# Placement of the convolution layer-norm steps in the pipelined prompt-attention loop

A Trainium2 kernel in raw Bass, reviewed for correctness before it was run.

## The reference

~~~python
import jax, jax.numpy as jnp
from jax import lax
import numpy as np
D_MODEL = 1024
BATCH = 1
SEQ = 1024
DEPTH = 1
DEC_BATCH = 8
DEC_SEQ = 8
PAST_LEN = 1024
PAGE_SIZE = 128
C_CONV = D_MODEL // 2
HEAD_DIM = 64
N_HEADS = D_MODEL // (2 * HEAD_DIM)
N_KV_HEADS = N_HEADS // 2
GROUP = N_HEADS // N_KV_HEADS
N_IDX_HEADS = 16
IDX_DIM = 64
TOPK_MAX = 256
Q_BLOCK = 128
CONV_WIDTH = 31
ROPE_THETA = 500000.0
ROPE_FRACTION = 4
D_MIX = C_CONV + N_HEADS * HEAD_DIM
D_FF = -(-(8 * D_MODEL) // (3 * 256)) * 256
IN_SPLIT_SIZES = (C_CONV, C_CONV, N_HEADS * HEAD_DIM, N_KV_HEADS * HEAD_DIM,
                  N_KV_HEADS * HEAD_DIM, N_IDX_HEADS * IDX_DIM, IDX_DIM)
D_IN = sum(IN_SPLIT_SIZES) + N_IDX_HEADS
kernel_name = 'hymba_conformer_dsa_decoder_step'
def rms_norm(x, g, eps=1e-6):
    xf = x.astype(jnp.float32)
    y = xf * lax.rsqrt(jnp.mean(xf * xf, axis=-1, keepdims=True) + eps)
    return (y * g.astype(jnp.float32)).astype(x.dtype)
def layer_norm(x, g, b, eps=1e-5):
    xf = x.astype(jnp.float32)
    mu = jnp.mean(xf, axis=-1, keepdims=True)
    xc = xf - mu
    y = xc * lax.rsqrt(jnp.mean(xc * xc, axis=-1, keepdims=True) + eps)
    return (y * g.astype(jnp.float32) + b.astype(jnp.float32)).astype(x.dtype)
def rope_partial(x, pos):
    rd = x.shape[-1] // ROPE_FRACTION
    half = rd // 2
    inv_freq = ROPE_THETA ** (-jnp.arange(half, dtype=jnp.float32) / half)
    ang = pos.astype(jnp.float32)[:, None] * inv_freq[None, :]
    cos = jnp.cos(ang)[:, None, :]
    sin = jnp.sin(ang)[:, None, :]
    xr = x[..., :rd].astype(jnp.float32)
    x1, x2 = xr[..., :half], xr[..., half:]
    rot = jnp.concatenate([x1 * cos - x2 * sin, x2 * cos + x1 * sin], axis=-1)
    return jnp.concatenate([rot.astype(x.dtype), x[..., rd:]], axis=-1)
def mixer_inputs(x, pos, norm_g, w_in, q_norm_g, k_norm_g):
    B, T, _ = x.shape
    h = rms_norm(x, norm_g)
    z = jnp.einsum('btd,de->bte', h, w_in)
    offs = np.cumsum(IN_SPLIT_SIZES).tolist()
    u_val, u_gate, q, k, v, qi, ki, wi = jnp.split(z, offs, axis=-1)
    u = u_val * jax.nn.sigmoid(u_gate)
    q = rope_partial(rms_norm(q.reshape(B, T, N_HEADS, HEAD_DIM), q_norm_g), pos)
    k = rope_partial(rms_norm(k.reshape(B, T, N_KV_HEADS, HEAD_DIM), k_norm_g), pos)
    v = v.reshape(B, T, N_KV_HEADS, HEAD_DIM)
    qi = rope_partial(qi.reshape(B, T, N_IDX_HEADS, IDX_DIM), pos)
    ki = rope_partial(ki[:, :, None, :], pos)[:, :, 0, :]
    wi = wi * ((N_IDX_HEADS * IDX_DIM) ** -0.5)
    return u, q, k, v, qi, ki, wi
def conv_mixer(u, past_u, dw_w, dw_b, ln_g, ln_b):
    full = jnp.concatenate([past_u, u], axis=1)
    y = lax.conv_general_dilated(full, dw_w[:, None, :], window_strides=(1,), padding='VALID',
                                 dimension_numbers=('NWC', 'WIO', 'NWC'),
                                 feature_group_count=C_CONV) + dw_b
    y = jax.nn.silu(layer_norm(y, ln_g, ln_b))
    return y, full[:, -(CONV_WIDTH - 1):]
def indexer_topk(qi, wi, ki, q_pos, topk):
    s = jnp.einsum('bthd,bsd->bths', qi.astype(jnp.float32), ki.astype(jnp.float32))
    score = jnp.einsum('bths,bth->bts', jax.nn.relu(s), wi.astype(jnp.float32))
    key_pos = jnp.arange(ki.shape[1], dtype=jnp.int32)
    causal = key_pos[None, :] <= q_pos[:, None]
    score = jnp.where(causal[None], score, -jnp.inf)
    _, sel = lax.top_k(score, topk)
    valid = sel <= q_pos[None, :, None]
    return sel, valid
def sparse_attend(q, k_sel, v_sel, valid):
    B, T = q.shape[:2]
    qg = q.reshape(B, T, N_KV_HEADS, GROUP, HEAD_DIM).astype(jnp.float32)
    s = jnp.einsum('btgrd,btkgd->btgrk', qg, k_sel.astype(jnp.float32)) * (HEAD_DIM ** -0.5)
    s = jnp.where(valid[:, :, None, None, :], s, -jnp.inf)
    p = jax.nn.softmax(s, axis=-1)
    o = jnp.einsum('btgrk,btkgd->btgrd', p, v_sel.astype(jnp.float32))
    return o.reshape(B, T, N_HEADS * HEAD_DIM).astype(q.dtype)
def prompt_attention(q, k, v, qi, wi, ki, topk):
    B, S = q.shape[:2]
    nb = S // Q_BLOCK
    bidx = jnp.arange(B)[:, None, None]
    def to_blocks(a):
        return jnp.moveaxis(a.reshape(B, nb, Q_BLOCK, *a.shape[2:]), 1, 0)
    def one_block(args):
        qb, qib, wib, pos_b = args
        sel, valid = indexer_topk(qib, wib, ki, pos_b, topk)
        return sparse_attend(qb, k[bidx, sel], v[bidx, sel], valid)
    pos = jnp.arange(S, dtype=jnp.int32).reshape(nb, Q_BLOCK)
    out = lax.map(one_block, (to_blocks(q), to_blocks(qi), to_blocks(wi), pos))
    return jnp.moveaxis(out, 0, 1).reshape(B, S, N_HEADS * HEAD_DIM)
def sample_attention(layer, q, k_new, v_new, qi, wi, ki_new, q_pos,
                     cache_k, cache_v, cache_idx_k, page_table, topk):
    DB, T = q.shape[:2]
    past = page_table.shape[1] * PAGE_SIZE
    bidx = jnp.arange(DB)[:, None, None]
    ki_past = cache_idx_k[layer, page_table].reshape(DB, past, IDX_DIM)
    ki_all = jnp.concatenate([ki_past, ki_new.astype(ki_past.dtype)], axis=1)
    sel, valid = indexer_topk(qi, wi, ki_all, q_pos, topk)
    in_past = (sel < past)[..., None, None]
    sp = jnp.minimum(sel, past - 1)
    phys = page_table[bidx, sp // PAGE_SIZE]
    off = sp % PAGE_SIZE
    sn = jnp.clip(sel - past, 0, T - 1)
    k_sel = jnp.where(in_past, cache_k[layer, phys, off], k_new[bidx, sn])
    v_sel = jnp.where(in_past, cache_v[layer, phys, off], v_new[bidx, sn])
    return sparse_attend(q, k_sel, v_sel, valid)
def merge_and_ffn(x, conv_out, attn_out, w_out, ffn_norm_g, w_gate, w_up, w_down):
    mix = jnp.concatenate([conv_out, attn_out.astype(conv_out.dtype)], axis=-1)
    x = x + jnp.einsum('bte,ed->btd', mix, w_out)
    h = rms_norm(x, ffn_norm_g)
    f = jax.nn.silu(jnp.einsum('btd,df->btf', h, w_gate)) * jnp.einsum('btd,df->btf', h, w_up)
    return x + jnp.einsum('btf,fd->btd', f, w_down)
def setup_inputs(seed: int = 0) -> dict:
    key = jax.random.key(seed)
    ks = jax.random.split(key, 24)
    f32 = jnp.float32
    n_pages = PAST_LEN // PAGE_SIZE
    n_used = DEC_BATCH * n_pages
    n_pool = n_used + n_used // 4
    def nrm(k, shape, scale=1.0):
        return jax.random.normal(k, shape, f32) * scale
    page_table = jax.random.permutation(ks[0], n_pool)[:n_used].reshape(DEC_BATCH, n_pages).astype(jnp.int32)
    return {
        'x_prompt': nrm(ks[1], (BATCH, SEQ, D_MODEL)),
        'x_sample': nrm(ks[2], (DEC_BATCH, DEC_SEQ, D_MODEL)),
        'cache_k': nrm(ks[3], (DEPTH, n_pool, PAGE_SIZE, N_KV_HEADS, HEAD_DIM)),
        'cache_v': nrm(ks[4], (DEPTH, n_pool, PAGE_SIZE, N_KV_HEADS, HEAD_DIM)),
        'cache_idx_k': nrm(ks[5], (DEPTH, n_pool, PAGE_SIZE, IDX_DIM)),
        'state_conv': nrm(ks[6], (DEPTH, DEC_BATCH, CONV_WIDTH - 1, C_CONV), 0.5),
        'page_table': page_table,
        'attn_norm_g': 1.0 + nrm(ks[7], (DEPTH, D_MODEL), 0.1),
        'w_in': nrm(ks[8], (DEPTH, D_MODEL, D_IN), D_MODEL ** -0.5),
        'q_norm_g': 1.0 + nrm(ks[9], (DEPTH, HEAD_DIM), 0.1),
        'k_norm_g': 1.0 + nrm(ks[10], (DEPTH, HEAD_DIM), 0.1),
        'conv_dw_w': nrm(ks[11], (DEPTH, CONV_WIDTH, C_CONV), CONV_WIDTH ** -0.5),
        'conv_dw_b': nrm(ks[12], (DEPTH, C_CONV), 0.01),
        'conv_ln_g': 1.0 + nrm(ks[13], (DEPTH, C_CONV), 0.1),
        'conv_ln_b': nrm(ks[14], (DEPTH, C_CONV), 0.01),
        'w_out': nrm(ks[15], (DEPTH, D_MIX, D_MODEL), D_MIX ** -0.5),
        'ffn_norm_g': 1.0 + nrm(ks[16], (DEPTH, D_MODEL), 0.1),
        'w_gate': nrm(ks[17], (DEPTH, D_MODEL, D_FF), D_MODEL ** -0.5),
        'w_up': nrm(ks[18], (DEPTH, D_MODEL, D_FF), D_MODEL ** -0.5),
        'w_down': nrm(ks[19], (DEPTH, D_FF, D_MODEL), D_FF ** -0.5),
    }
def reference(x_prompt, x_sample, cache_k, cache_v, cache_idx_k, state_conv, page_table,
              attn_norm_g, w_in, q_norm_g, k_norm_g, conv_dw_w, conv_dw_b, conv_ln_g, conv_ln_b,
              w_out, ffn_norm_g, w_gate, w_up, w_down):
    B, S = x_prompt.shape[:2]
    DB, T = x_sample.shape[:2]
    past = page_table.shape[1] * PAGE_SIZE
    topk_p = min(TOPK_MAX, S // 4)
    topk_s = min(TOPK_MAX, (past + T) // 4)
    pos_p = jnp.arange(S, dtype=jnp.int32)
    pos_s = past + jnp.arange(T, dtype=jnp.int32)
    xp, xs = x_prompt, x_sample
    kp_l, vp_l, ip_l, cp_l, ks_l, vs_l, is_l, cs_l = [], [], [], [], [], [], [], []
    for l in range(DEPTH):
        u, q, k, v, qi, ki, wi = mixer_inputs(xp, pos_p, attn_norm_g[l], w_in[l], q_norm_g[l], k_norm_g[l])
        zero_buf = jnp.zeros((B, CONV_WIDTH - 1, C_CONV), u.dtype)
        conv_out, conv_state = conv_mixer(u, zero_buf, conv_dw_w[l], conv_dw_b[l], conv_ln_g[l], conv_ln_b[l])
        attn_out = prompt_attention(q, k, v, qi, wi, ki, topk_p)
        xp = merge_and_ffn(xp, conv_out, attn_out, w_out[l], ffn_norm_g[l], w_gate[l], w_up[l], w_down[l])
        kp_l.append(k); vp_l.append(v); ip_l.append(ki); cp_l.append(conv_state)
        u, q, k, v, qi, ki, wi = mixer_inputs(xs, pos_s, attn_norm_g[l], w_in[l], q_norm_g[l], k_norm_g[l])
        conv_out, conv_state = conv_mixer(u, state_conv[l].astype(u.dtype), conv_dw_w[l], conv_dw_b[l],
                                          conv_ln_g[l], conv_ln_b[l])
        attn_out = sample_attention(l, q, k, v, qi, wi, ki, pos_s, cache_k, cache_v, cache_idx_k,
                                    page_table, topk_s)
        xs = merge_and_ffn(xs, conv_out, attn_out, w_out[l], ffn_norm_g[l], w_gate[l], w_up[l], w_down[l])
        ks_l.append(k); vs_l.append(v); is_l.append(ki); cs_l.append(conv_state)
    return (xp, xs,
            jnp.stack(kp_l), jnp.stack(vp_l), jnp.stack(ip_l), jnp.stack(cp_l),
            jnp.stack(ks_l), jnp.stack(vs_l), jnp.stack(is_l), jnp.stack(cs_l))
_drawn_inputs = setup_inputs
def setup_inputs(seed=0):
    import zlib
    import numpy as np
    out = dict(_drawn_inputs(seed))
    spreads = {}
    factors = {'q_norm_g': 5.734, 'conv_dw_b': 6.399, 'conv_ln_b': 8.0}
    for name, (base, spread) in spreads.items():
        noise = np.random.default_rng([zlib.crc32(name.encode()), seed]).standard_normal(out[name].shape)
        drawn = base * np.exp(spread * noise) if base else spread * noise
        out[name] = __import__('jax').numpy.asarray(drawn.astype(out[name].dtype))
    for name, factor in factors.items():
        out[name] = (out[name] * factor).astype(out[name].dtype)
    return out
~~~

## The kernel before

This version passed the check below.

Parts that the change does not touch are left out, as marked.

~~~python
from contextlib import ExitStack
import numpy as np
import concourse.bass as bass
from concourse import mybir
F32 = mybir.dt.float32
F32R = mybir.dt.float32r
BF16 = mybir.dt.bfloat16
I32 = mybir.dt.int32
ALU = mybir.AluOpType
ACT = mybir.ActivationFunctionType
AX_X = mybir.AxisListType.X
P = 128
D = 1024
S = 1024
NS, TS = 8, 8
PAST, PAGE = 1024, 128
NPG = PAST // PAGE
C = 512
NH, NKV, HD = 8, 4, 64
NI, ID = 16, 64
TOPK = 256
W = 31
F = 2816
KT = D // P
CT = C // P
SR = NS * TS
ROWS = S + SR
NT = S // P + 1
SAMPLE = NT - 1
SKEYS = PAST + TS
FIRST = TOPK // P
NSEL = S // P - FIRST
U_VAL, U_GATE, Q_AT, KV_AT = 0, C, 2 * C, 2 * C + NH * HD
QI_AT = KV_AT + 2 * NKV * HD
KI_AT = QI_AT + NI * ID
KIW = ID + NI
FAR = -2.0e38
TAKEN = -3.0e38
DROP = -1.0e30
RMS_EPS, LN_EPS = 1e-6, 1e-5
RAW, SLOTS = 2, 6
N_KIW, N_U, N_QI, N_KV, N_Q, N_OUT, N_FFN = 0, 1, 9, 17, 21, 25, 33
FG = F // P // 2
BLOCKS = [(0, 384), (384, 768), (768, ROWS)]
ALL = [SAMPLE] + list(range(S // P))
SEL = [SAMPLE] + list(range(FIRST, S // P))
TILES = ALL[1:] + [SAMPLE]
CHUNKS = [[], SEL, SEL, ALL, TILES]
BASE = [sum(len(c) for c in CHUNKS[:i]) for i in range(6)]
NB = len(BLOCKS)
HALF, BLK = ROWS // 2, ROWS // 4
QUARTERS = [(j * BLK, (j + 1) * BLK) for j in range(4)]
SIDE_BY_SIDE = 4
OUT_ORDER = [(m, *BLOCKS[j]) for m, j in [(0, 0), (0, 1), (1, 0), (1, 1), (2, 0), (2, 1), (0, 2), (1, 2), (2, 2)]]
OUT_ORDER += [(3, *BLOCKS[j]) for j in range(NB)]
OUT_ORDER += [(m, *b) for b in QUARTERS for m in range(SIDE_BY_SIDE, KT)]
NOUT = len(OUT_ORDER)
BANKS_OUT, SUMS_BANK = 7, 7
def out_last(m):
    return max(s for s in range(NOUT) if OUT_ORDER[s][0] == m) + 1
def quarter_done(b):
    return NOUT - 4 * (3 - b) - 1
ROW_TILES = [(0, 96), (96, 192), (192, BLK)]
PASSES = 2
NPAIR = PASSES * FG
NOPS, RING, ND = 14, 7, 4
HIGHS = NOPS + ND
KI_LOWS = 4
RING_AT = (6, 7, 8, 9, 10, 11, 5)
DOWN_RAW = 4
X_BANK, Y_BANK, Z_BANK = (0, 1), (2, 3), (4, 5)
B11, T1, T2, T3, B21, B22, T4 = range(7)
STEP_B = (B11, T2, T3, T4, B21, T1, B22)
STEP_BANK = (X_BANK, Y_BANK, Z_BANK, X_BANK, Y_BANK, Z_BANK, X_BANK)
B_AT = {B11: (0, 0), B22: (4, 0), T2: (0, BLK), T3: (4, BLK), T4: (0, HALF), B21: (0, HALF + BLK), T1: (4, HALF)}
RAW_BEFORE = 16 * len(range(0, N_FFN, RAW))
MADE = ({"E11": 1, "E21": 2, "E12": 3, "E22": 4, T1: 5, T2: 6, T3: 7, T4: 8},
        {"E11": 1, "E21": 2, "E12": 3, "E22": 4, T3: 5, T2: 6, T4: 7, T1: 8})
MADE_FROM = {B11: "E11", B21: "E21", B22: "E22"}
B_HI_ORDER = (B11, T2, T3, B21, T4, T1, B22)
B_LO_ORDER = STEP_B
DOWN_BANK = (6, 7, 2, 3, 6, 7, 2, 3, 6, 7, 4, 5, 6, 7, 4, 5)
SUM21, SUM11, SUM22, SUM12 = range(1, 5)
GATE_DONE = {SUM21: 5, SUM11: 7, SUM22: 10, SUM12: 13}
UP_DONE = {SUM21: 6, SUM11: 8, SUM22: 12, SUM12: 14}
def high_made(i, opening):
    if opening:
        return i + 1 if i < 11 else i + 3
    return i + 1 if i < 7 else i + 3 if i < 11 else i + 5
def down_high_made(d, opening):
    if opening:
        return 12 + d if d < 2 else 15 + d
    return 8 + d if d < 2 else 12 + d
SCALED = (FG - 3, FG - 2)
COUNT_ACT = (2, 4)
COUNT_DVE = tuple(k for k in range(NSEL) if k not in COUNT_ACT)
HALVINGS = 11
TAPS = 4
TAP_GROUPS = [(w, min(w + TAPS, W)) for w in range(0, W, TAPS)]
NEW_TAP_STEPS = CT * 4 * len(TAP_GROUPS)
JOIN = 5
ROUNDS = HALVINGS + JOIN
SAMPLE_RELUS = {0: (3,), 1: (4, 5), 2: (6,), 3: (7,)}
CONV_HEADS = 45
LN_AT = (46, 49, 50, 54, 56, 58)
U_TAPS = (0, 13, 28, 43, 47)
QI_TAPS = {0: 54, 2: 68, 7: 76, 9: 86}
EARLY, LATE = 3, 2
def tap_order():
    left = [[(ct, j) for j in range(W)] for ct in range(CT)]
    order = []
    for first, last, known in [(0, U_TAPS[1], 1), (U_TAPS[1], QI_TAPS[9], EARLY), (QI_TAPS[9], CT * W, CT)]:
        while len(order) < last:
            chains = [c for c in left[:known] if c][:2]
            for c in chains[:last - len(order)]:
                order.append(c.pop(0))
    return order
TAP_ORDER = tap_order()
TAP_AT = {tap: q for q, tap in enumerate(TAP_ORDER)}
assert all(TAP_AT[ct, 0] >= U_TAPS[ct] for ct in range(CT))
def taps_through(ct):
    return max(q for q, tap in enumerate(TAP_ORDER) if tap[0] == ct and q < QI_TAPS[9]) + 1
SAMPLE_AT = (8, 24, 40, 56)
LOWS_AT = (7, 6, 6, 6, 7, 7, 7, 7, 7)
VALUES_AT = (16, 32, 47, 63)
SROWS = NKV // 2 * TS * 2
NORMS = ALL[1:-1] + [SAMPLE, S // P - 1]
LATE_QUERY = NT - 2
QUERY_ORDER = [0, SAMPLE] + list(range(1, S // P))
def rows_of(t):
    return SR if t == SAMPLE else P
def cols_of(t):
    return slice(t * P, t * P + rows_of(t))
def acc_at(t):
    return sum((j + 1) * P for j in range(FIRST, t))
def added(n):
    return n // NI * (NI + 1) + n % NI + 1
def dve_parts(n):
    return max(0, n + 1 - 4 * NH)
def mask_at(t):
    return sum((j + 1) * P for j in range(t))
K_ID, K_TRI, K_COS, K_SIN = 0, P, 2 * P, 2 * P + NT * 16
K_M = K_SIN + NT * 16
K_E = K_M + SR
K_NEW = K_E + P
K_GQ = K_NEW + TS
K_GK = K_GQ + HD
K_CW = K_GK + HD
K_CB = K_CW + CT * W
K_LG = K_CB + CT
K_LB = K_LG + CT
K_IOTA = K_LB + CT
K_FEW = K_IOTA + 8
K_GQC = K_FEW + NSEL + 1
K_GF = K_GQC + 1
K_GA = K_GF + KT
K_HALF = K_GA + KT
K_END = K_HALF + HALVINGS
ROT = 16
def shape_constants():
    f = np.zeros((P, K_END), np.float32)
    f[:, K_ID:K_ID + P] = np.eye(P)
    after = np.arange(P)[None, :] > np.arange(P)[:, None]
    f[:, K_TRI:K_TRI + P] = np.where(after, FAR, 0.0)
    half = HD // 8
    inv = (500000.0 ** (-np.arange(half, dtype=np.float32) / half)).astype(np.float32)
    pos = np.arange(S, dtype=np.float32).reshape(S // P, P).T
    pos = np.concatenate([pos, np.zeros((P, 1), np.float32)], 1)
    pos[:SR, SAMPLE] = PAST + np.arange(SR) % TS
    ang = (pos[:, :, None] * inv).astype(np.float32).astype(np.float64)
    cos, sin = np.cos(ang), np.sin(ang)
    f[:, K_COS:K_SIN] = np.concatenate([cos, cos], 2).reshape(P, -1)
    f[:, K_SIN:K_M] = np.concatenate([-sin, sin], 2).reshape(P, -1)
    r, c = np.arange(P)[:, None], np.arange(SR)[None, :]
    f[:, K_M:K_M + SR] = r % TS == c % TS
    f[:NI, K_E:K_E + P] = np.arange(NI)[:, None] == np.arange(P)[None, :] // TS
    f[:, K_IOTA:K_FEW] = np.arange(8)
    f[:, K_HALF:K_END] = 0.5 ** np.arange(1, HALVINGS + 1)
    for k in range(NSEL + 1):
        keys = SKEYS if k == NSEL else (FIRST + k + 1) * P
        f[:, K_FEW + k] = keys - TOPK if k in COUNT_DVE else keys - 2 * TOPK
    f[:SR, K_NEW:K_NEW + TS] = np.where(np.arange(TS)[None, :] > np.arange(SR)[:, None] % TS, FAR, 0.0)
    b = np.zeros((P, P + NS * SR + SR), np.float32)
    b[:, 0:P] = np.where(after, DROP, 0.0)
    bt, s, gt = np.arange(SR)[:, None, None], np.arange(NS)[None, :, None], np.arange(SR)[None, None, :]
    b[:SR, P:P + NS * SR] = ((bt // TS == s) & (bt % TS == gt % TS)).reshape(SR, -1)
    b[:SR, P + NS * SR:] = np.where(np.arange(SR)[:, None] // TS == np.arange(SR)[None, :] // TS, 0.0, DROP)
    return f, b
def decoder_program(nc, A, O):
    ctx = ExitStack()
    with ctx:
        def sb(name, shape, dt=F32):
            return ctx.enter_context(nc.sbuf_tensor(name, shape, dt))
        def sem(name):
            return ctx.enter_context(nc.semaphore(name))
        t_base = (nc.sbuf_base + 31) // 32 * 32
        hi_t = sb("hi_t", [P, KT, ROWS], F32R)
        lo_t = sb("lo_t", [P, KT, ROWS], F32R)
        w_base = (nc.sbuf_base + 31) // 32 * 32
        w_hi = sb("w_hi", [P, SLOTS, D], F32R)
        w_lo = sb("w_lo", [P, SLOTS, D], F32R)
        w_raw = sb("w_raw", [P, RAW, D])
        kf = sb("kf", [P, K_END])
        kb = sb("kb", [P, P + NS * SR + SR], BF16)
        ident_r = sb("ident_r", [P, P], F32R)
        half_neg = sb("half_neg", [P, 4 * NT])
        rs = sb("rs", [P, NT])
        rs1 = sb("rs1", [P, 12])
        rt = sb("rt", [P, 2, SAMPLE * 16])
        wi_tok = sb("wi_tok", [P, NT, NI])
        wts = sb("wts", [NI, SR])
        kin_t = sb("kin_t", [P, SR])
        m8 = sb("m8", [P, 8])
        ones = sb("ones", [P, P])
        stat = sb("stat", [P, 2, 16])
        sst = sb("sst", [P, 4])
        rinv = sb("rinv", [P, 8])
        lnr = sb("lnr", [P, NT])
        pages = sb("pages", [1, NS * NPG], I32)
        s_lo = sb("s_lo", [P, NSEL + 1])
        s_hi = sb("s_hi", [P, NSEL + 1])
        s_mid = sb("s_mid", [P, NSEL + 1])
        s_cnt = sb("s_cnt", [P, NSEL + 1])
        s_few = sb("s_few", [P, NSEL + 1])
        s_up = sb("s_up", [P, NSEL + 1])
        s_add = sb("s_add", [P, NSEL + 1])
        s_m8 = sb("s_m8", [P, NSEL + 1, 8])
        s_eq = sb("s_eq", [P, 2, NSEL + 1, 8])
        s_thr = sb("s_thr", [P, 2, NSEL + 1])
        s_bad = sb("s_bad", [P, 1])
        s_row = sb("s_row", [1, P + 1])
        s_flag = sb("s_flag", [1, 1], I32)
        hk = sb("hk", [P, 2, NT * NKV])
        arena = (nc.sbuf_base + 31) // 32 * 32
        room = nc.sbuf_usable_end - arena
        def at(name, off, shape, dt=F32):
            return nc.alloc_sbuf_tensor_at(name, shape, dt, offset=arena + off)
        def at_w(name, off, shape, dt=F32):
            return nc.alloc_sbuf_tensor_at(name, shape, dt, offset=w_base + off)
        xt = at("xt", 0, [P, KT, ROWS])
        sq = [[at("sq0", 34816, [P, KT // 2, 384]), at("sq1h", 55296, [P, KT // 2, 384])],
              [at("sq0_b", 40960, [P, KT // 2, 384]), at("sq1h_b", 64512, [P, KT // 2, 384])]]
        diag = at("diag", 61440, [P, 3, P])
        qi_tok = at("qi_tok", 0, [P, NSEL + 1, D])
        kiw_t = at("kiw_t", 50944, [KIW, ROWS])
        qs_t = [at("qs_t0", 28672, [P, NI, P], F32R), at_w("qs_t1", 4096, [P, NI, P], F32R)]
        ki_hh = at_w("ki_hh", 0, [P, S], F32R)
        ki_ll = at_w("ki_ll", (2 * SLOTS - 1) * D * 4, [P, S], F32R)
        qs_tok = at_w("qs_tok", (SLOTS - 1) * D * 4, [P, NI, 2 * ID], F32R)
        acc = at("acc", 40960, [P, acc_at(S // P)])
        sacc = at("sacc", 57856, [SR, SKEYS])
        w_all = at("w_all", 71200, [P, NS, SR])
        rl = at("rl", 61984, [P, 2, S])
        rl_new = at("rl_new", 70176, [P, SR])
        rl3 = [rl[:, 0, :], rl[:, 1, :], at_w("rl_2", 12288, [P, S])]
        kiw = at("kiw", 71200, [P, NT, KIW])
        kis_t = [at(f"kis_t{i}", 4096 * i, [P, PAST]) for i in range(NS // 2)]
        qis_t = at("qis_t", 4096 * NSEL, [P, NS, NI, TS])
        mneg = at("mneg", 0, [P, mask_at(S // P)], BF16)
        smneg = at("smneg", 9216, [SR, SKEYS], BF16)
        v_tok = at("v_tok", 11296, [P, NT, NKV * HD])
        mcnt = at("mcnt", 28672, [P, mask_at(S // P)], BF16)
        smcnt = at("smcnt", 37888, [SR, SKEYS], BF16)
        s_w = at("s_w", 40064, [P, ROUNDS, NSEL + 1])
        k_t = at("k_t", 20512, [P, 2, SR])
        qst = at("qst", 29760, [P, 3, NH * HD])
        hsq = at("hsq", 35904, [P, 2, NH * HD])
        hsq_k = at("hsq_k", 20512, [P, NT, NKV * HD])
        rt_k = at("rt_k", 20512, [P, 2, NT * NKV * 16])
        left = at("left", 20512, [P, 2, SKEYS])
        k_tok = at("k_tok", 61984, [P, NT, NKV * HD])
        PU = W - 1
        u = at("u", 29216, [P, CT, PU + S])
        us = at("us", 46080, [P, CT, NS * (PU + TS)])
        y_e = at("y_e", 50944, [P, EARLY, S])
        cst = at("cst", 64000, [SR, 2, C])
        sig = at("sig", 64000, [P, 2, 384])
        u_last = at("u_last", 68352, [P, CT, PU + SR])
        us_a = at("us_a", 21024, [P, CT, NS * (PU + TS)])
        tap_p = at("tap_p", 25888, [P, NS, TS, TAPS])
        y = at("y", 37952, [P, CT, ROWS])
        u_a = [at("u_a2", 29856, [P, PU + S]), at("u_a3", 55360, [P, PU + S])]
        q_ld = at_w("q_ld", 4096, [P, 2, NH * HD])
        q_t = at_w("q_t", 8192, [P, 4, SR])
        q_blk = at_w("q_blk", 9216, [P, NS, 2, SROWS])
        sm = [at_w(f"sm{i}", off, [P, S]) for i, off in enumerate((16384, 20480, 45056))]
        pt = [at_w(f"pt{i}", off, [P, S]) for i, off in enumerate((0, 24576))]
        o_tok = at_w("o_tok", 12288, [P, NH * HD])
        ysq = at_w("ysq", 38912, [P, CT, 384])
        lnd = at_w("lnd", 14336, [P, 3, P])
        ysq_2 = at("ysq_2", 64256, [P, CT, 320])
        lnd_2 = at("lnd_2", 55360, [P, 3, P])
        p_s = at_w("p_s", 28672, [P, PAST + SR])
        pt_s = at_w("pt_s", 33024, [P, NPG, P])
        o_s = at("o_s", 59584, [P, P])
        mix_s = at("mix_s", 60096, [P, CT, SR])
        smx = at("smx", 61120, [SR, SR], BF16)
        pt_s9 = at("pt_s9", 71200, [SR, P])
        late_k = [at(f"late_k{i}", 21024 + 8192 * i, [P, 2, PAST]) for i in range(2)]
        late_v = [at(f"late_v{i}", 21024 + 8192 * i, [P, NPG, NKV * HD]) for i in range(2)]
        kt_b = [at_w("kt_b0", 2 * SLOTS * D * 4, [P, 2, PAST]), at("kt_b1", 61984, [P, 2, PAST])]
        v_b = [at_w("v_b0", 2 * SLOTS * D * 4, [P, NPG, NKV * HD]), at("v_b1", 61984, [P, NPG, NKV * HD])]
        x1 = at("x1", 0, [P, KT, ROWS])
        ex = at("ex", 34816, [P, 4, 4, BLK])
        raw_up = at("raw_up", 52224, [P, 2, D])
# ... lines 306 to 321 left out
        q_scr = nc.dram_tensor("q_scratch", [NT, P, NH * HD], F32, kind="Internal").ap()
        u_scr = nc.dram_tensor("u_scratch", [P, CT - LATE, PU + S], F32, kind="Internal").ap()
        us_scr = nc.dram_tensor("us_scratch", [P, CT, NS * (PU + TS)], F32, kind="Internal").ap()
        y_scr = nc.dram_tensor("y_scratch", [P, EARLY, S], F32, kind="Internal").ap()
        ps = ctx.enter_context(nc.psum_tensor("ps", [P, 8, 512], F32))
# ... lines 327 to 905 left out
        def _(pe):
# ... lines 907 to 1110 left out
            KB = [(0, 512), (512, 1024), (1024, SKEYS)]
# ... lines 1112 to 1140 left out
            NA = NH * (S // P)
# ... lines 1142 to 1193 left out
            def output_transposes(i):
# ... lines 1195 to 1200 left out
                if ended > 0:
                    pe.wait_ge(sot_ready, ended)
                if sum(v < NH * (i + 1) + 3 for v in LN_AT) // 3 > 0:
                    pe.wait_ge(yn_ready, sum(v < NH * (i + 1) + 3 for v in LN_AT) // 3)
                for j in range(4):
                    mm = pe.transpose(ps[:, 7, j * P:(j + 1) * P], o_tok[:, j * P:(j + 1) * P], ident)
                mm.then_inc(ot_ps, 1)
            def layer_norm_sum(v):
                k = v // 3
                a, z = BLOCKS[k]
                n = LN_AT[v] if v < len(LN_AT) else NA + 4
                pe.wait_ge(spt_ready, 2 * sum(at + 1 <= n for at in SAMPLE_AT))
                pe.wait_ge(so_ready, sum(at <= n for at in VALUES_AT))
# ... lines 1214 to 1220 left out
                if v % 3 == 0:
                    n = LN_AT[v] if v < len(LN_AT) else NA + 4
                    pe.wait_ge(qt_lo, min(S // P, (n - 5) // NH + 2))
                    pe.wait_ge(mixa_hi, (n - 3) // NH)
# ... lines 1225 to 1269 left out
            def norm_taken(n):
                v = sum(at < n for at in LN_AT) - 1
                if v >= 0:
                    pe.wait_ge((yc_ready, lnv_ready, yn_ready)[v % 3], v // 3 + 1)
# ... lines 1274 to 1309 left out
            for n in range(NA + 4):
# ... lines 1311 to 1332 left out
                if n % NH == 3 and NH < n < NA:
                    output_transposes(n // NH - 1)
                if n in LN_AT:
                    layer_norm_sum(LN_AT.index(n))
            pe.wait_ge(sm_done, NA)
            def row_sums(b):
# ... lines 1339 to 1456 left out
        def _(act):
# ... lines 1458 to 1676 left out
            NA = NH * (S // P)
# ... lines 1678 to 1752 left out
            for n in range(NA + 4):
# ... lines 1754 to 1786 left out
                if n - 2 in VALUES_AT:
                    take_sample_outputs(VALUES_AT.index(n - 2))
                if n - 1 in LN_AT:
                    layer_norm_step(LN_AT.index(n - 1))
                if n == NA + 1:
                    take_conv(1)
# ... lines 1793 to 1932 left out
        def _(dve):
# ... lines 1934 to 2124 left out
            LEFT = [(k, part) for k in range(NSEL) for part in range(3)]
# ... lines 2126 to 2292 left out
            NA = NH * (S // P)
# ... lines 2294 to 2394 left out
            for n in range(NA + 4):
                if n - 1 in LN_AT:
                    layer_norm_step(LN_AT.index(n - 1))
                if n in SAMPLE_AT:
                    sample_max(SAMPLE_AT.index(n))
# ... lines 2400 to 2403 left out
                if n >= 2 and n - 2 < NA:
                    take_weights(n - 2)
                if n % NH == LOWS_AT[n // NH] and n < NA - NH and n - 1 not in LN_AT:
                    query_lows(n // NH + 1)
                if n % NH == 2 and n > NH:
                    outputs(n // NH - 1)
                if n < NA:
# ... lines 2411 to 2413 left out
                    filled = until
                if n % NH == 6 and n in LN_AT:
                    query_lows(n // NH + 1)
                if n == 0:
# ... lines 2418 to 2710 left out
_OUTS = [
# ... lines 2712 to 2717 left out
def kernel(**inputs):
# ... lines 2719 to 2732 left out
    f[:, K_GQC] = np.tile(np.concatenate([np.ones(ROT, np.float32), a["q_norm_g"][0][ROT:]]), 2)
# ... lines 2734 to 2753 left out
    A = {k: nc.dram_tensor(f"in_{k}", v.shape, mybir.dt.from_np(v.dtype), kind="ExternalInput").ap()
         for k, v in arrays.items()}
    O = {k: nc.dram_tensor(f"out_{k}", s, F32, kind="ExternalOutput").ap() for k, s, _ in _OUTS}
# ... lines 2757 to 2761 left out
~~~

## The change

The convolution branch's layer norm is threaded through the 68-trip prompt-attention loop. `LN_AT` names the trips at which the tensor engine issues the sums, squared sums and broadcasts for the first two row blocks, and the vector and scalar engines take each result one trip later. The change moves three of the six steps one trip later, to 47, 55 and 57. This gives the taps and query work before each step more time, and puts the query low parts back in their ordinary slot at trips 47 and 55.

~~~diff
--- before.py
+++ after.py
@@ -101,9 +101,9 @@
 JOIN = 5
 ROUNDS = HALVINGS + JOIN
 SAMPLE_RELUS = {0: (3,), 1: (4, 5), 2: (6,), 3: (7,)}
 CONV_HEADS = 45
-LN_AT = (46, 49, 50, 54, 56, 58)
+LN_AT = (47, 49, 50, 55, 57, 58)
 U_TAPS = (0, 13, 28, 43, 47)
 QI_TAPS = {0: 54, 2: 68, 7: 76, 9: 86}
 EARLY, LATE = 3, 2
 def tap_order():
~~~

## The check

The check is the build for the chip, then a run in the instruction-level simulator with its race detector on. The run must end, and the outputs must be finite and agree with the reference within bounds. The ways it can end:

A. it passes
B. a data race: two accesses to the same memory (SBUF, PSUM or DRAM) that nothing orders, a PSUM bank conflict among them
C. a semaphore race: a wait that different increments can meet, or an increment or clear that is not ordered with a wait and can change what the wait sees
D. deadlock or hang: instructions wait on each other for ever, whether the build finds the cycle, the simulator stops, or the run times out
E. NaN or inf turns up in an output or on the way
F. wrong values: finite, but they differ from the reference by more than the check allows
G. a read of memory that was never written or still holds another tile's data, or an access out of bounds
H. the build refuses the kernel: no space, an operand or instruction that the hardware rules do not allow, or a check of the builder such as low-precision accumulation
I. the chip stops the program with an error

## The review, before the run

Constants: `NH = 8` and `NA = 64`, so the three engine loops run n = 0..67. `LN_AT` goes from (46, 49, 50, 54, 56, 58) to (47, 49, 50, 55, 57, 58). No buffer, shape, dtype or arithmetic changes. The risk is order between engines.

**Query lows (DVE).** This is safe.
- Before, trips 46 and 54 ran them through `if n % NH == 6 and n in LN_AT`. Trips 47 and 55 were suppressed by `n - 1 not in LN_AT`.
- After, neither 46 nor 54 is in `LN_AT`, so the ordinary test fires at 47 and 55 (`LOWS_AT[5]` and `LOWS_AT[6]` are 7, and both trips are below 56). Each of `query_lows(6)` and `query_lows(7)` still runs exactly once.
- PE's `qt_lo` wait is `min(8, (n - 5) // 8 + 2)`. It gives 7 at n = 47 and 8 at n = 55, the same values as at 46 and 54. DVE meets it in trips 47 and 55, ahead of its layer-norm steps at 48 and 56.

**Output transposes.** This is safe. `mixa_hi` waits for `(n - 3) // NH`: 5 at 46 and 47, 6 at 54 and 55. The `yn_ready` count in `output_transposes` has threshold `8(i+1)+3`, which is 51 or 59 here. The number of entries below each is unchanged, 3 and 6.

**Sample outputs (`so_ready`).** This is the place that deserves the least trust. `layer_norm_sum(v)` waits for `so_ready` at `sum(at <= n for at in VALUES_AT)`, with `VALUES_AT = (16, 32, 47, 63)`.
- For v = 0, the old n = 46 gave 2. The new n = 47 gives 3, because the new slot coincides with a sample-value slot.
- By its name and use, `so_ready` counts ACT's evacuation of sample outputs. The third is issued under `if n - 2 in VALUES_AT: take_sample_outputs(...)`, at ACT trip 49.
- So PE at the end of trip 47 waits for ACT to reach trip 49.

ACT must first finish trip 48, which now contains `if n - 1 in LN_AT: layer_norm_step(0)`. That step consumes the sum PE has not issued, either directly or through DVE's `yc_ready`. DVE also starts trip 48 with its own `layer_norm_step(0)`, waiting on the same sum. It therefore cannot prepare head 48, whose scores PE has not issued either.

The cycle is: PE 47 `layer_norm_sum(0)` → `so_ready >= 3` → ACT 49 → ACT 48 `layer_norm_step(0)` → PE 47 `layer_norm_sum(0)`. No later increment can break it, since each engine runs its stream in order.

The old schedule avoided this. At 46 only two sample outputs were required. The step at PE 49 needed three, and ACT supplies the third in its trip 49, before the step it takes at trip 50. The other moved step of the same kind, v = 3 at 55, still needs three, which would already be supplied.

**Sample transposes (`spt_ready`).** This is a second new coupling. For v = 4, n = 57 makes `at + 1 <= n` true for 56, so the wait rises from 6 to 8. The producers are in omitted code. If they run in trip 58 after the layer-norm step, this is a similar cycle; if in trip 57, it is fine. The old step at 58 already needed 8. Trip 47 comes first anyway.

**PSUM bank 7 and data races.** The waits in `layer_norm_sum` appear to drain the bank shared by sample, query and output work. They are recomputed from `LN_AT`, so they become stricter here. `norm_taken` is derived from the same tuple. An unordered overwrite is unlikely.

**Numerics and uninitialised reads.** The operands are the same and the steps keep their relative order, so nothing new appears here.

**What could save it.** `so_ready` might be raised somewhere other than `take_sample_outputs`, or ACT's step for v = 0 might wait for nothing, with its trips 48 and 49 independent of head 48. Both seem unlikely, because both consumers call the step for every v and the naming is consistent.

Chances: A 8%, B 3%, C 1%, D 84%, E 0.5%, F 2%, G 0.5%, H 0.5%, I 0.5%.

Forecast: D.

## The result

The version deadlocked.

~~~text
DeadlockException: Deadlock detected!
simulate(): machine quiescent with 11 timeline(s) still parked — deadlock:
  core 0 I-11060: parked on SemWait { wait: SyncWait { sync_type: semaphore, id: 216, ant_name: Some("pt_ps"), wait_mode: sem_ge_imm, wait_value: Some(47), wait_reg: None }, receive_overhead_ns: 4 }
  core 0 I-13689: parked on SemWait { wait: SyncWait { sync_type: semaphore, id: 195, ant_name: Some("mean_mm"), wait_mode: sem_ge_imm, wait_value: Some(1), wait_reg: None }, receive_overhead_ns: 7 }
  core 0 I-13690: parked on DeviceAcquire { device: Engine { engine: DVE, component: WAIT_STAGE }, role: OTHER, parts: DeviceParts { mask: 65535, mode: 0 } }
  core 0 I-13691: parked on DeviceAcquire { device: Engine { engine: DVE, component: WAIT_STAGE }, role: OTHER, parts: DeviceParts { mask: 65535, mode: 0 } }
  core 0 I-13692: parked on DeviceAcquire { device: Engine { engine: DVE, component: WAIT_STAGE }, role: OTHER, parts: DeviceParts { mask: 65535, mode: 0 } }
  core 0 I-13695: parked on DeviceAcquire { device: Engine { engine: DVE, component: WAIT_STAGE }, role: OTHER, parts: DeviceParts { mask: 65535, mode: 0 } }
  core 0 I-2119: parked on SemWait { wait: SyncWait { sync_type: semaphore, id: 229, ant_name: Some("sqk_done"), wait_mode: sem_ge_imm, wait_value: Some(4), wait_reg: None }, receive_overhead_ns: 0 }
  core 0 I-2872: parked on SemWait { wait: SyncWait { sync_type: semaphore, id: 199, ant_name: Some("lnv_ready"), wait_mode: sem_ge_imm, wait_value: Some(1), wait_reg: None }, receive_overhead_ns: 35 }
  core 0 I-2874: parked on DeviceAcquire { device: Engine { engine: Pool, component: WAIT_STAGE }, role: OTHER, parts: DeviceParts { mask: 65535, mode: 0 } }
  core 0 I-2877: parked on DeviceAcquire { device: Engine { engine: Pool, component: WAIT_STAGE }, role: OTHER, parts: DeviceParts { mask: 65535, mode: 0 } }
  core 0 I-6309: parked on SemWait { wait: SyncWait { sync_type: semaphore, id: 235, ant_name: Some("so_ready"), wait_mode: sem_ge_imm, wait_value: Some(3), wait_reg: None }, receive_overhead_ns: 12 }
  Core 0: DVE waits for PE, PE waits for DVE.
  The program has branches, so an instruction said to be still to come may never run.
  Core 0: DVE is stuck at I-13689 (TensorTensor, kernel.py:2343): mean_mm (Sem195) is 0 and must be >= 1. PE I-6317 (Matmult, kernel.py:1229) would add 1, but comes 8 instructions after I-6309, where PE is stuck; 2 more instructions would add to it.
[cut]
~~~

## The repair

A later version passed the same check. Against the failing version:

~~~diff
--- before.py
+++ after.py
@@ -96,19 +96,19 @@
 COUNT_DVE = tuple(k for k in range(NSEL) if k not in COUNT_ACT)
 HALVINGS = 11
 TAPS = 4
 TAP_GROUPS = [(w, min(w + TAPS, W)) for w in range(0, W, TAPS)]
 NEW_TAP_STEPS = CT * 4 * len(TAP_GROUPS)
 JOIN = 5
 ROUNDS = HALVINGS + JOIN
 SAMPLE_RELUS = {0: (3,), 1: (4, 5), 2: (6,), 3: (7,)}
 CONV_HEADS = 45
-LN_AT = (47, 49, 50, 55, 57, 58)
+LN_AT = (48, 49, 50, 55, 57, 58)
 U_TAPS = (0, 13, 28, 43, 47)
 QI_TAPS = {0: 54, 2: 68, 7: 76, 9: 86}
 EARLY, LATE = 3, 2
 def tap_order():
     left = [[(ct, j) for j in range(W)] for ct in range(CT)]
     order = []
     for first, last, known in [(0, U_TAPS[1], 1), (U_TAPS[1], QI_TAPS[9], EARLY), (QI_TAPS[9], CT * W, CT)]:
         while len(order) < last:
             chains = [c for c in left[:known] if c][:2]
~~~

## Why

**The fault.** `LN_AT` sets the trip at which PE issues each of the first six layer-norm steps, and the same number sets how many sample outputs that step must wait for. In `layer_norm_sum` the line is `pe.wait_ge(so_ready, sum(at <= n for at in VALUES_AT))`, with `VALUES_AT = (16, 32, 47, 63)`.

- At n = 46, the passing version, the sum is 2 (16 and 32).
- At n = 47, the failing version, it is 3, because `at <= n` now includes the slot of the same trip.

**Position in the code.** PE is parked at I-6309, which waits for `so_ready` at 3. The Matmult I-6317 that raises `mean_mm` comes 8 instructions later. `mean_mm` is 0, so this is the first sum, v = 0, and 3 is the count for trip 47. Two more instructions would add to `mean_mm`, which fits one for each of the three entries of `BLOCKS`.

DVE is parked at I-13689, which needs `mean_mm` at 1. Its loop opens each trip with `if n - 1 in LN_AT: layer_norm_step(...)`, so the step for v = 0 stands at the head of DVE trip 48. The tool's summary reads "DVE waits for PE, PE waits for DVE", which, read as a direct wait, places the third `so_ready` increment on DVE, behind that step.

**The circle.** PE cannot pass I-6309 until DVE passes I-13689. DVE cannot pass I-13689 until PE reaches I-6317. The Pool wait on `lnv_ready` at 1 follows from this, since that is a later product of the same layer norm. The wait on `pt_ps` at 47 also looks like a consequence. Its engine is not named, but its number falls between PE's and DVE's, as the ACT block does in the source.

**The repair.** One number changes, 47 to 48. The required count does not fall: `sum(at <= 48 ...)` is still 3. What moves is the other side. PE asks for the sum at the end of trip 48, and DVE takes it at the head of trip 49. DVE therefore finishes trip 48 with no sum outstanding. Since the repaired version passes, the third increment must be reachable by DVE before its step in trip 49. The wait is still there and is still met, so this cures the circle rather than silencing the check.

**What has nothing to do with it.** The repair keeps 55 and 57, so those two moves are harmless. At 57 the `spt_ready` wait rises from 6 to 8, and the passing run shows that it can be met. For v = 0 that wait is 6 at trips 46, 47 and 48 alike. The query lows are placed in trips 47 and 55 in both the failing and the repaired version. `qt_lo` is 7 and `mixa_hi` is 5 at trips 47 and 48 alike.

**What is not settled.** The line that raises `so_ready` is among those left out, and the message is cut before it explains PE's wait. If the increment is on DVE, it stands after the step at the head of trip 48 in the failing version and before the step at the head of trip 49 in the repaired one, which leaves DVE trip 48 if its place does not depend on `LN_AT`. Going back to 46 with 55 and 57 kept was not run.

## On a chip

A chip would hang in the same way, because the two waits are semaphore waits in the program itself and no other engine's increment breaks the circle. The Trainium skill's "Debugging Trainium Hangs" gives an unsatisfiable set of semaphore waits as a cause of kernel hangs. That the chip hangs is an inference from that page and the simulator's run; no chip run is shown.

## The review in hindsight

The forecast was right. The deciding step was evaluating the wait at both trips: "the old n = 46 gave 2. The new n = 47 gives 3, because the new slot coincides with a sample-value slot". It then asked whether the third increment stood behind the consumer of the sum not yet issued.

There is one real flaw. The review took `so_ready` to be ACT's "by its name and use" and built its circle through ACT trips 48 and 49. The tool's summary puts the circle between PE and DVE. The review had noted that DVE opens trip 48 with its own step on the same sum, but treated that as a side effect rather than the holder.

The second suspicion, `spt_ready` rising to 8 at n = 57, was left open with a condition attached. The repaired version keeps 57 and passes, so it was not a fault.

## What to carry to other kernels

When a schedule number is both the slot of a step and the argument of a wait count, evaluate every such count at the old and the new value, and look first where the new slot equals an entry of another schedule under a `<=` test. If a count rises, find the increment that supplies it and check that it stands ahead of the step that consumes this slot's result, in the producing engine's own order. A repair need not lower the count: here 48 moves the consumer past the increment with the count still 3, and every other wait of the moved step has to be evaluated again at the new slot.
